# A change to a kernel

A Trainium2 kernel in Tile. Each change is traced through the code before it is run; then its result is given, and at the end why.

## The inputs

From the reference program:

~~~python
D_MODEL = 1024
BATCH = 1
SEQ = 512
DEPTH = 1
HG_HEADS = 8
HG_DK = 128
HG_DV = D_MODEL // HG_HEADS
HG_CHUNK = 32
NSA_HEADS = 8
NSA_GROUPS = 2
NSA_REP = NSA_HEADS // NSA_GROUPS
NSA_DK = 128
NSA_DV = 128
CMP_BLOCK = 32
CMP_STRIDE = 16
CMP_HIDDEN = 128
SLC_BLOCK = 64
SLC_TOPK = 16
WINDOW = 512
Q_BLOCK = 64
FORCE_SCORE = 1e4
REL_BUCKETS = 32
REL_MAX_DIST = 128
N_GROUPS = 4
EXP_PER_GROUP = 8
N_EXPERTS = N_GROUPS * EXP_PER_GROUP
TOPK_IN_GROUP = 2
D_EXPERT = D_MODEL // 2
MOE_BLOCK = 128
ALPHA = (2 * DEPTH) ** 0.25
BETA = (8 * DEPTH) ** -0.25
SPLITS = (HG_HEADS * HG_DK, HG_HEADS * HG_DK, HG_HEADS * HG_DV, HG_HEADS * HG_DV,
          NSA_HEADS * NSA_DK,
          NSA_GROUPS * NSA_DK, NSA_GROUPS * NSA_DV,
          NSA_GROUPS * NSA_DK, NSA_GROUPS * NSA_DV,
          NSA_GROUPS * NSA_DK, NSA_GROUPS * NSA_DV,
          3 * NSA_HEADS, D_MODEL, D_MODEL)
D_IN = sum(SPLITS)
ATTN_HEADS = 8
HEAD_DIM = 64
ATTN_WIDTH = ATTN_HEADS * HEAD_DIM
def setup_inputs(seed=0):
    out = dict(first_inputs(seed))
    for name, value in second_inputs(seed + 1).items():
        if name != "x":
            out[name + "_2"] = value
    return out
def setup_inputs(seed=0):
    import zlib
    import numpy as np
    out = dict(_drawn_inputs(seed))
    spreads = {}
    factors = {'b_in': 5.132,
     'hg_lb_logits': 3.791,
     'hg_norm_w': 4.41,
     'cmp_pos_k': 8.0,
     'cmp_w1_k': 3.522,
     'cmp_b1_k': 8.0,
     'cmp_w2_k': 3.661,
     'cmp_pos_v': 5.787,
     'cmp_b1_v': 8.0,
     'rel_bias': 2.907,
     'router_grp_b': 8.0,
     'router_exp_b': 5.01,
     'norm_mix_g_2': 8.0,
     'norm_ffn_g_2': 5.503,
     'norm_final_g_2': 2.893,
     'b_fgate_2': 8.0,
     'b_router_group_2': 8.0,
     'b_router_expert_2': 8.0}
    for name, (base, spread) in spreads.items():
        noise = np.random.default_rng([zlib.crc32(name.encode()), seed]).standard_normal(out[name].shape)
        drawn = base * np.exp(spread * noise) if base else spread * noise
        out[name] = __import__('jax').numpy.asarray(drawn.astype(out[name].dtype))
    for name, factor in factors.items():
        out[name] = (out[name] * factor).astype(out[name].dtype)
    return out
~~~

## The kernel

This version passes the check below. Parts that the changes do not touch are left out, as marked.

~~~python
import math
from contextlib import ExitStack
import numpy as np
import concourse.bass as bass
import concourse.tile as tile
from concourse import mybir
F32 = mybir.dt.float32
F32R = mybir.dt.float32r
BF16 = mybir.dt.bfloat16
U8 = mybir.dt.uint8
I32 = mybir.dt.int32
AF = mybir.ActivationFunctionType
ALU = mybir.AluOpType
AX = mybir.AxisListType
PSUM = bass.MemoryType.PSUM
DRAM = bass.MemoryType.DRAM
P = 128
T = 512
TB = 4
D = 1024
KC = 8
NH = 8
NE = 32
# ... lines 24 to 30 left out
CAP = 64
ALPHA = 2.0 ** 0.25
NEG = -1e30
BW = 928
# ... lines 35 to 44 left out
C_THR = 656
C_N = 664
# ... lines 47 to 89 left out
    def add(self, stack, n, side="right"):
# ... lines 91 to 103 left out
    def __call__(self, stack, bufs=1, side="left", space=None):
# ... lines 105 to 109 left out
def body(tc, I, out, dbg=None):
    nc = tc.nc
    V, S, G, PE, SY = nc.vector, nc.scalar, nc.gpsimd, nc.tensor, nc.sync
    dbg = dbg or {}
    pool = _Pools(tc)
    uid = [0]
    def tl(pl, shape, dt=F32, tag=None, bufs=None):
        uid[0] += 1
        kw = {} if bufs is None else {"bufs": bufs}
        return pl.tile(list(shape), dt, tag=tag, name=f"{tag}_{uid[0]}", **kw)
    def f(ap):
        return ap.bitcast(F32)
    top = ExitStack()
    with top:
# ... lines 124 to 132 left out
        cst = tl(cp, [P, C_N], tag="cst")
# ... lines 134 to 142 left out
        ln1c = tl(cp, [P, 16], tag="ln1c")
# ... lines 144 to 148 left out
        modx = tl(cp, [P, 4, 16], tag="modx")
        big = pool(top)
        acc_ = tl(big, [P, TB * D], tag="acc")
        acc = acc_.rearrange("p (t d) -> p t d", t=TB)
        o_f = acc_.rearrange("p (k t) -> p k t", k=KC)
        hi_ = tl(big, [P, TB * D], F32R, tag="hi")
        lo_ = tl(big, [P, TB * D], F32R, tag="lo")
        h_hi, h_lo = [t.rearrange("p (k t) -> p k t", k=KC) for t in (hi_, lo_)]
        hh, hl = [t.rearrange("p (t d) -> p t d", t=TB) for t in (hi_, lo_)]
        def act(out_, in_, fn, bias=None, scale=1.0, accum=None):
            kw = {} if accum is None else {"accum_out": accum}
            S.activation(out_, in_, fn, bias=zero_c[:in_.shape[0]] if bias is None else bias, scale=scale, **kw)
        def split(hi, lo, src, he=None, le=None):
            if he is None:
                S.copy(hi, src)
            else:
                he.tensor_copy(hi, src)
            (le or V).tensor_tensor(lo, src, f(hi), op=ALU.subtract)
# ... lines 167 to 169 left out
        def row(pl, src_ap, n, tag, bufs=None):
# ... lines 171 to 173 left out
        def modrow(pl, b, i, tag, bufs=None):
# ... lines 175 to 188 left out
        def proj_t(o, w, c0, xh, xl, m=P):
# ... lines 190 to 192 left out
        def load_split(wp, src, le=None, width=256, pieces=1, defer=False):
# ... lines 194 to 199 left out
            def go(k):
# ... lines 201 to 204 left out
            for t_ in todo:
                t_()
            return hi, lo
        def finish_stats(pl, st, tagp):
            mv = tl(pl, [P, 2], tag=tagp + "mv")
            rs = tl(pl, [P, 1], tag=tagp + "rs")
            V.bn_aggr(mv, st)
            rsqrt_pool(rs, mv[:, 1:2], 1e-5, 1)
            return mv[:, 0:1], rs
        def stats(pl, xt, tagp):
            st = tl(pl, [P, 2, 6], tag=tagp + "st")
            for i in range(2):
                V.bn_stats(st[:, i, :], xt[:, 512 * i:512 * i + 512])
            return finish_stats(pl, st, tagp)
        def rms(pl, xt, tagp):
            ss = tl(pl, [P, 2], tag=tagp + "ss")
            scr = tl(pl, [P, D], tag="rscr", bufs=1)
            act(scr, xt, AF.Square, accum=ss[:, 0:1])
            G.tensor_scalar(ss[:, 0:1], ss[:, 0:1], 1.0 / D, 1e-6, op0=ALU.mult, op1=ALU.add)
            G.tensor_tensor(ss[:, 1:2], ss[:, 0:1], mhalf[:, 0:1], op=ALU.pow)
            return ss[:, 1:2]
        def dump(name, hi, lo):
            if name in dbg:
                with ExitStack() as es:
                    dp = pool(es)
                    for k in range(KC):
                        t_ = tl(dp, [P, T], tag="dbgt")
                        td = t_ if len(hi.shape) == 3 else t_.rearrange("p (t j) -> p t j", t=TB)
                        V.tensor_add(td, f(hi[:, k]), f(lo[:, k]))
                        SY.dma_start(dbg[name][:, k, :], t_)
        def router_w(pl, ws, bs):
            w = tl(pl, [P, KC, 36], tag="rw", bufs=1)
            b = tl(pl, [P, 36], tag="rb", bufs=1)
            for ap, c0, n in ws:
                SY.dma_start(w[:, :, c0:c0 + n], ap.rearrange("(k p) f -> p k f", p=P))
            for ap, c0, n in bs:
                SY.dma_start(b[:, c0:c0 + n], ap.partition_broadcast(P))
# ... lines 242 to 268 stand in the diff
            if ln is None:
                return wf, b2
            centre()
            b3 = const(ln[:, 8:16], wf, "rb3")
            V.tensor_tensor(wf, wf, wide(ln[:, 0:8]), op=ALU.mult)
            centre()
            return wf, b2, b3
        class Route:
            def __init__(self, lgt, bank):
                def t_(shape, tag, dt=F32):
                    return tl(rp, shape, dt, tag="r_" + tag, bufs=1)
                self.lgt, self.bank = lgt, bank
                self.t = {k: t_([P, TB, n], k) for k, n in (("ge", 4), ("og", 4), ("ex", 4), ("sel", 8), ("ae", 8),
                                                            ("o1", 8), ("o2", 8), ("pick", 8), ("wv", NE))}
                self.c = {k: t_([P, TB], k) for k in ("gm", "gi", "m1", "i1", "m2", "i2", "gp", "e2", "w1")}
                self.t4 = t_([P, TB, 4, 8], "t4")
                self.rb = t_([P, TB, NE], "rb", BF16)
# ... lines 286 to 323 stand in the diff
                o = self.bank("tr")
                for tb in range(a, b):
                    for t2 in range(tb + 1):
                        PE.matmul(o[:, NE * tb:NE * tb + NE], tri[:, 0:P] if t2 == tb else tri[:, P:2 * P], self.rb[:, t2, :],
                                  start=t2 == 0, stop=t2 == tb)
                V.scalar_tensor_tensor(rt[:, ts], o[:, NE * a:NE * b].rearrange("p (t e) -> p t e", t=n), 1.0, self.rb[:, ts],
                                       op0=ALU.add, op1=ALU.mult)
                if "posm" in dbg and b == TB:
                    SY.dma_start(dbg["posm"], rt)
            def weights(self, a, b):
                n = b - a
                t, c = self.t, {k: v[:, a:b] for k, v in self.c.items()}
                ts = slice(a, b)
                def bc(x, m):
# ... lines 338 to 363 stand in the diff
                            cst[:, C_IO64:C_IO64 + CAP].unsqueeze(1).unsqueeze(1).to_broadcast(w), op=ALU.is_equal)
        def gather_k(o, d, hs, k, tbs, first=True, last=True):
            for tb in tbs:
                for i, h in enumerate(hs):
                    PE.matmul(o, h[:, tb, k * P:(k + 1) * P], d[:, tb, :],
                              start=first and tb == 0 and i == 0, stop=last and tb == TB - 1 and i == 1)
        def slot_weights(d, wlx, o, n, pl):
# ... lines 371 to 373 left out
                    PE.matmul(o[:, 4 * pp:4 * pp + 4], d[:, tb, P * pp:P * pp + P],
                              wlx[:, tb, 2 * pp:2 * pp + 2, :].rearrange("p e l -> p (e l)"),
                              start=tb == 0, stop=tb == TB - 1)
            for j in range(2):
                hf = slice(CAP * j, CAP * j + CAP)
# ... lines 379 to 407 stand in the diff
                self.w = [w.rearrange("(q b) d f -> q b d f", b=4) for w in (w1, w3, w2)]
                self.F, self.FC = F, F // P
                self.wpool, self.more = wpool, more
                self.jobs = [j for p_ in range(NPAIR) for j in self.thunks(self.static(p_), wpool, p_)]
                self.tiles = {}
# ... lines 413 to 416 left out
            def emit(self, n):
                while self.done < min(n, len(self.jobs)):
                    self.jobs[self.done](self.tiles)
                    self.done += 1
            def thunks(self, get, wpool, key, half=1):
                def kview(ap):
                    return ap.rearrange("(k p) f -> p k f", p=P)
                def mk(nm, j, s_, shape, parts):
                    def go(d):
                        t = tl(wpool, shape, tag="w")
                        for dst, src in parts:
                            SY.dma_start(dst(t), src())
                        d[key, nm, j, s_] = t
                    return go
# ... lines 431 to 433 left out
                if F == 512:
                    for i, nm in enumerate("gu"):
                        for s_ in range(KC // kg):
                            for j in range(2):
                                out_.append(mk(nm, j, s_, [P, kg, F], [
# ... lines 439 to 452 left out
                for s_ in range(self.FC // kd):
                    for j in range(2):
                        out_.append(mk("d", j, s_, [P, kd, D], [
                            (lambda t: t, lambda j=j, s_=s_: kview(get(2, j))[:, kd * s_:kd * s_ + kd, :])]))
                return out_
            def run(self, hs, acc, grow, side, lead):
# ... lines 459 to 461 left out
                with es:
# ... lines 463 to 469 left out
                    def gather(pmx, wlx, pl, n):
                        w = n * CAP
                        d = tl(pl, [P, TB, w], F32R, tag="D")
                        onehot(d, pmx, n)
                        xT = tl(pl, [P, KC, w], tag="xT")
                        kb = 512 // w
                        for k2 in range(KC // kb):
                            o = bk("gu").rearrange("p (k s) -> p k s", k=kb)
                            for kk in range(kb):
                                gather_k(o[:, kk], d, hs, kb * k2 + kk, range(TB))
                            (S.copy if k2 % 2 else V.tensor_copy)(xT[:, kb * k2:kb * k2 + kb, :], o)
                        return d, xT, slot_weights(d, wlx, bk("m"), n, rp if n == 4 else pl)
                    def gateup(ga, pp, ws, key, half=1, last=False):
                        kg = 4 // half
                        d, xT, wsl = ga
                        mp = mpx[0]
                        def spread(DT=None):
                            o = bk("m")
                            for tb in range(TB):
                                PE.matmul(o[:, tb * P:(tb + 1) * P], d[:, tb, P * pp:P * pp + P], identr, start=True, stop=True)
                            if DT is None:
# ... lines 491 to 497 stand in the diff
                            for k in range(KC):
                                for j in range(2):
                                    c0 = P * pp + CAP * j
                                    w = ws[key, "gu"[i] if big_ else "gu", j, k // kg][:, k % kg]
                                    PE.matmul(gu[i][CAP * j:CAP * j + CAP], xT[:, k, c0:c0 + CAP],
                                              w if big_ else w.rearrange("p i f -> p (i f)"), start=k == 0, stop=k == KC - 1)
# ... lines 504 to 510 stand in the diff
                        if last:
                            self.wpool.n += -self.wpool.n % len(self.wpool.s)
                            kt = [tl(self.wpool, [P, 4, 512], tag="w").bitcast(F32R) for _ in range(2)]
                            DT = DT(kt[0][:, 0, :])
                        o = bk("m")
                        for k in range(FC):
                            PE.transpose(o[:, k * P:(k + 1) * P], sg[:, k * P:(k + 1) * P], ident)
                        few = half > 1 or big_
                        gT = tl(mp, [P, FC, P], tag="gy" if few else "gT", bufs=1)
                        S.copy(gT, o[:, 0:F].rearrange("p (k t) -> p k t", k=FC))
# ... lines 521 to 529 left out
                        def scale(n):
                            sl = slice(512 * n, 512 * n + 512)
                            yh, yl = ys[n] = [kt[n][:, 1 + i, :] if last else
                                              tl(mp, [P, 512], F32R, tag=t, bufs=1 if few else 4) for i, t in enumerate(("yh", "yl"))]
                            yt = tl(mp, [P, 512], tag="gy" if few else "yt", bufs=1 if few else 2)
                            V.tensor_tensor(yt, os_[n], grow[:, sl], op=ALU.mult)
                            split(yh, yl, yt, le=le)
                        def comb(tb, n, bk=bk, cb=cb):
                            sl = slice(512 * n, 512 * n + 512)
                            o = bk(cb)
                            PE.matmul(o, DT[:, tb * P:(tb + 1) * P], ys[n][0], start=True, stop=False)
                            PE.matmul(o, DT[:, tb * P:(tb + 1) * P], ys[n][1], start=False, stop=True)
                            V.tensor_add(acc[:, tb, sl], acc[:, tb, sl], o)
                        if few and not last:
                            for n in range(2):
                                scale(n)
# ... lines 546 to 555 left out
                    with ExitStack() as ls:
# ... lines 557 to 561 left out
                        with tc.For_i(0, n, 1) as it:
# ... lines 563 to 570 left out
                            with tc.For_i(0, NQUAD, 1) as iq:
# ... lines 572 to 577 left out
                                for pp in range(2):
# ... lines 579 to 586 left out
                                    st = gateup(gl, 0, ws, "x", 4)
# ... lines 588 to 597 left out
                    st, late = gu_(0), None
                    for p_ in range(NPAIR):
# ... lines 600 to 603 left out
                        late = cm
                        st = nx
# ... lines 606 to 612 left out
        def bank(tag="pj"):
            return tl(ps, [P, 512], tag=tag, bufs=BANKS[tag])
# ... lines 615 to 668 left out
        def win(c0, n=256):
# ... lines 670 to 929 left out
        with ExitStack() as es:
# ... lines 931 to 1052 left out
            def qproj(h):
# ... lines 1054 to 1061 left out
                bias = tl(ns, [P, BW], tag="bias")
# ... lines 1063 to 1065 left out
            def scores(h, br, qs):
                g = h // 4
                qf, qh, ql, bias = qs
# ... lines 1069 to 1099 left out
            def cmp_scores(h, qs):
                g = h // 4
                qf, qh, ql, bias = qs
# ... lines 1103 to 1106 left out
                cs = tl(ns, [P, 4, 32], tag="cs")
# ... lines 1108 to 1112 left out
                V.tensor_reduce(cx[:, 4:8], cs, axis=AX.X, op=ALU.add)
                V.reciprocal(cx[:, 8:12], cx[:, 4:8])
                V.tensor_mul(cx[:, 8:12], cx[:, 8:12], gate[:, :, 3 * h])
                V.tensor_mul(cx[:, 8:12], cx[:, 8:12], cst[:, C_RM:C_RM + 4])
                V.tensor_tensor(cs, cs, cx[:, 8:12].unsqueeze(2).to_broadcast([P, 4, 32]), op=ALU.mult)
                return cs
            def cmp_values(h, cs, op):
                tp = bank("up")
                PE.transpose(tp[:, 0:P], cs.rearrange("p r n -> p (r n)"), ident)
# ... lines 1122 to 1127 left out
            for h in range(NH):
                sc1 = scores(h, 1, qs)
                cs = cmp_scores(h, qs)
# ... lines 1131 to 1133 left out
                if nq is not None:
                    sc0 = scores(h + 1, 0, nq)
                values(h, 1, sc1, op)
                cmp_values(h, cs, op)
                S.copy(o_f[:, h, :], op)
# ... lines 1139 to 1141 left out
        rp = pool(top)
        gp = pool(top)
        rt = tl(rp, [P, TB, NE], tag="rt")
        wl = tl(rp, [P, TB, NE, 2], F32R, tag="wl")
        nex = tl(rp, [P, 2], I32, tag="nex")
        mg_hi, mg_lo = [t.rearrange("p (t k j) -> p k t j", t=TB, k=KC) for t in (hi_, lo_)]
        rows = pool(rx, side="right")
        g1 = modrow(rows, 0, 2, "g1")
        lg_ = row(rows, I["ln1_g"][0], D, "lg")
# ... lines 1151 to 1156 stand in the diff
            def merge(k, t):
                m1 = tl(br, [P, T], tag="m1", bufs=3)
                SY.dma_start(m1, m1d[k])
                V.tensor_add(t, t, m1)
                t = t.rearrange("p (t j) -> p t j", t=TB)
                split(mg_hi[:, k], mg_lo[:, k], t)
# ... lines 1163 to 1165 left out
        slots = _Slots(pool, wx, NA1)
        wp2 = pool(rx, side="right")
        lt = pool(rx, bufs=2, side="right")
        wo = []
        for c in range(4):
            cs = slice(256 * c, 256 * c + 256)
            pl, n = (wp, "") if c < 2 else (wp2, c)
# ... lines 1173 to 1200 stand in the diff
            else:
                V.bn_stats(st1[:, tb, c0 // 2, :], y)
        def A(tb):
# ... lines 1204 to 1294 stand in the diff
        hres = pool(hx, side="right")
        g2 = modrow(hres, 0, 5, "g2")
        moe1.emit(NA1 + NB1)
        pa.close()
        comb1 = moe1.run((hh, hl), acc, g2, "right", ld1)
# ... lines 1300 to 1302 left out
        BANKS = {"pj": 2, "tr": 2, "up": 2, "o": 2}
# ... lines 1304 to 1312 left out
        with ExitStack() as es:
            g_hi, g_lo = h_hi, h_lo
            def win2(c0, n=256, **kw):
                return load_split(wp, I["w_in_2"][0, :, c0:c0 + n], width=264, **kw)
            wv = []
            with ExitStack() as e2:
                rows = pool(e2)
                s3 = pool(e2, bufs=2)
                lg_ = row(rows, I["ln2_g"][0], D, "lg2")
                lb_ = row(rows, I["ln2_b"][0], D, "lb2")
                wv = [win2(1024 + 256 * c, 256 + 8 * c, le=G, pieces=8, defer=True) for c in range(2)]
                parts = [p_ for w in wv for p_ in w[2]]
                shm = modrow(rows, 1, 0, "shm")
                scm = modrow(rows, 1, 1, "scm")
                st, mv, rs, xn, tps = {}, {}, {}, {}, {}
# ... lines 1328 to 1343 left out
                def modulate(tb, shift):
                    xn[tb] = tl(s3, [P, D], tag="xn")
                    for n in range(2):
                        sl = slice(512 * n, 512 * n + 512)
# ... lines 1348 to 1532 left out
        with ExitStack() as es:
# ... lines 1534 to 1536 left out
            for c in range(4):
                cs = slice(256 * c, 256 * c + 256)
# ... lines 1539 to 1543 left out
            rows = pool(es)
            lt = pool(es, bufs=1)
            scol = modx[:, 3, 0:8]
            gtm = modrow(rows, 1, 2, "gtm")
            shf = modrow(rows, 1, 3, "shf")
            scf = modrow(rows, 1, 4, "scf")
            wre = I["w_router_expert_2"][0]
            bre = I["b_router_expert_2"][0]
            rw = router_w(rows, [(I["w_router_group_2"][0], 0, 4)] + [(wre[g], 4 + 8 * g, 8) for g in range(4)],
                          [(I["b_router_group_2"][0], 0, 4)] + [(bre[g], 4 + 8 * g, 8) for g in range(4)])
            wf, rb2 = fold_router(lt, rw, scol, modx[:, 2, 8:16], bank)
            lgt = tl(rp, [P, TB, 36], tag="lgt")
            r2 = Route(lgt, bank)
            ss4 = tl(lt, [P, TB, 4], tag="ss4")
            r3 = tl(lt, [P, TB, 2], tag="r3")
            scr = tl(lt, [P, 256], tag="scr")
            ys, hT, lg2 = {}, {}, {}
            def W(tb, c):
                o = bank(("pj", "up", "o")[c % 3] if tb < TB - 1 else "pj")
                proj_n(o[:, 0:256], (w_hi, w_lo), 256 * c, 256 * c + 256, c_hi, c_lo, tb)
                return o
            def E(tb, c, o):
                if c == 0:
                    ys[tb] = tl(lt, [P, D], tag="y4", bufs=2)
                cs = slice(256 * c, 256 * c + 256)
                x3 = acc[:, tb, cs]
                V.tensor_tensor(ys[tb][:, cs], o[:, 0:256], gtm[:, cs], op=ALU.mult)
                V.tensor_add(x3, x3, ys[tb][:, cs])
                act(scr, x3, AF.Square, accum=ss4[:, tb, c:c + 1])
            def turn_(tb, c, n):
                if c == 0:
                    hT[tb] = tl(lt, [P, KC, P], tag="hTr", bufs=1)
                tp = bank("tr")
                for k in range(2 * n):
                    kk = 2 * c + k
                    PE.transpose(tp[:, k * P:(k + 1) * P], acc[:, tb, kk * P:(kk + 1) * P], ident)
                S.copy(hT[tb][:, 2 * c:2 * c + 2 * n, :], tp[:, 0:2 * n * P].rearrange("p (k t) -> p k t", k=2 * n))
            def R(tb):
                V.tensor_reduce(r3[:, tb, 0:1], ss4[:, tb, :], axis=AX.X, op=ALU.add)
                G.tensor_scalar(r3[:, tb, 0:1], r3[:, tb, 0:1], 1.0 / D, 1e-6, op0=ALU.mult, op1=ALU.add)
# ... lines 1584 to 1602 stand in the diff
            with tc.manual_schedule(engines={V.engine, G.engine, PE.engine}):
                prev = None
                for tb in range(TB):
                    for c in range(4):
                        o = W(tb, c)
                        if prev:
                            t_, c_, o_ = prev
                            E(t_, c_, o_)
                            if c_ == 1:
# ... lines 1612 to 1638 stand in the diff
        hx = ExitStack()
        hres = pool(hx, side="right")
        gtf = modrow(hres, 1, 5, "gtf")
        moe2 = Moe(I["w_expert_gate_2"][0].rearrange("g e d f -> (g e) d f"), I["w_expert_up_2"][0].rearrange("g e d f -> (g e) d f"),
                   I["w_expert_down_2"][0].rearrange("g e f d -> (g e) f d"), 256, wpool, NW2, NC2)
        pb.close()
        comb2 = moe2.run((hh, hl), acc, gtf, "right", ld2)
        hx.close()
        with ExitStack() as es:
            ps = pool(es, space=PSUM)
            lt = pool(es, bufs=2)
            nf = row(lt, I["norm_final_g_2"], D, "nf", bufs=1)
            for tb in range(TB):
                y = acc[:, tb, :]
                for n in range(2):
                    comb2(tb, n, bank, "o")
                rs = rms(lt, y, "r3")
                o = tl(lt, [P, D], tag="of")
                V.scalar_tensor_tensor(o, y, rs, nf, op0=ALU.mult, op1=ALU.mult)
# ... lines 1658 to 1660 left out
_INS = [
    "x", "c", "ada_w", "ada_b", "w_in", "b_in", "hg_lb_logits", "hg_norm_w", "cmp_pos_k", "cmp_w1_k", "cmp_b1_k",
    "cmp_w2_k", "cmp_pos_v", "cmp_w1_v", "cmp_b1_v", "cmp_w2_v", "rel_bias", "w_br_hg", "w_br_nsa", "w_out",
    "ln1_g", "ln1_b", "router_grp_w", "router_grp_b", "router_exp_w", "router_exp_b", "exp_w1", "exp_w3",
# ... lines 1665 to 1668 left out
def kernel(**inputs):
    import concourse.bacc as bacc
    from concourse.bass_utils import run_bass_kernel_spmd
    nc = bacc.Bacc("TRN2", target_bir_lowering=False, num_devices=1)
    data = {name: np.ascontiguousarray(inputs[name]) for name in _INS}
# ... lines 1674 to 1683 left out
~~~

## The check

Each version is built for the chip and then run in the instruction-level simulator with its race detector on. The run must end, and the outputs must be finite and agree with the reference within bounds. A version can fail by a data race, a semaphore race, a deadlock, NaN or inf, wrong values, a read of memory that it has not written, or a refusal by the build. The simulator fills memory that was never written with NaN and refuses most reads of bytes that still belong to an earlier tile. Tile gives a tile its slot at its first write; tiles of one tag take their slots in the order in which the code first writes them, while other ready work may be reordered; a deadlock over slots is found when the kernel is built.

## Change 1, to the kernel above

~~~diff
--- before.py
+++ after.py
@@ -242,27 +242,28 @@
             return w, b
         def fold_router(pl, rw, scol, shcol, bank, ln=None):
             w, b = rw
-            wf = tl(pl, [P, KC, 36], tag="rwf", bufs=1)
-            shb = tl(pl, [P, KC, P], tag="hTr", bufs=1)
+            wf, t = [tl(pl, [P, KC, 36], tag=n, bufs=1) for n in ("rwf", "rwt")]
+            ones = tl(pl, [P, P], tag="ones", bufs=1)
+            t1 = tl(pl, [P, 36], tag="rw1", bufs=1)
+            V.memset(ones, 1.0)
             def wide(c):
                 return c.unsqueeze(2).to_broadcast([P, KC, 36])
+            def total(x):
+                V.tensor_reduce(t1, x.rearrange("p k n -> p n k"), axis=AX.X, op=ALU.add)
+                o = bank("tr")
+                PE.matmul(o[:, 0:36], ones, t1, start=True, stop=True)
+                return o[:, 0:36]
             def const(col, w_, tag, plus=None):
-                V.tensor_copy(shb, col.unsqueeze(2).to_broadcast([P, KC, P]))
-                o = bank("tr")
-                for k in range(KC):
-                    PE.matmul(o[:, 0:36], shb[:, k, :], w_[:, k, :], start=k == 0, stop=k == KC - 1)
+                V.tensor_tensor(t, w_, wide(col), op=ALU.mult)
+                o = total(t)
                 r = tl(pl, [P, 36], tag=tag, bufs=1)
                 if plus is None:
-                    V.tensor_copy(r, o[:, 0:36])
+                    V.tensor_copy(r, o)
                 else:
-                    V.tensor_tensor(r, o[:, 0:36], plus, op=ALU.add)
+                    V.tensor_tensor(r, o, plus, op=ALU.add)
                 return r
             def centre():
-                o = bank("tr")
-                V.memset(shb[:, 0, :], 1.0)
-                for k in range(KC):
-                    PE.matmul(o[:, 0:36], shb[:, 0, :], wf[:, k, :], start=k == 0, stop=k == KC - 1)
-                V.scalar_tensor_tensor(wf, o[:, 0:36].unsqueeze(1).to_broadcast([P, KC, 36]), -1.0 / D, wf,
+                V.scalar_tensor_tensor(wf, total(wf).unsqueeze(1).to_broadcast([P, KC, 36]), -1.0 / D, wf,
                                        op0=ALU.mult, op1=ALU.add)
             V.tensor_tensor(wf, w, wide(scol), op=ALU.mult)
             b2 = const(shcol, w, "rb2", b)
@@ -286,38 +287,35 @@
             def first_max(self, l, io, n, a, b, m, e, ix, o):
                 m, ix = self.c[m][:, a:b], self.c[ix][:, a:b]
                 e, o = self.t[e][:, a:b], self.t[o][:, a:b]
-                V.tensor_reduce(m, l, axis=AX.X, op=ALU.max)
+                yield lambda: V.tensor_reduce(m, l, axis=AX.X, op=ALU.max)
                 if b - a == 1:
-                    e, o, l, io = e[:, 0], o[:, 0], l[:, 0], io[:, 0]
-                    V.scalar_tensor_tensor(e, l, m, io, op0=ALU.is_equal, op1=ALU.mult)
-                    V.tensor_reduce(ix, e, axis=AX.X, op=ALU.min)
-                    V.tensor_scalar(o, io, ix, None, op0=ALU.is_equal)
+                    yield lambda: V.scalar_tensor_tensor(e[:, 0], l[:, 0], m, io[:, 0], op0=ALU.is_equal, op1=ALU.mult)
+                    yield lambda: V.tensor_reduce(ix, e, axis=AX.X, op=ALU.min)
+                    yield lambda: V.tensor_scalar(o[:, 0], io[:, 0], ix, None, op0=ALU.is_equal)
                     return
                 w = [P, b - a, n]
-                V.tensor_tensor(e, l, m.unsqueeze(2).to_broadcast(w), op=ALU.is_equal)
-                V.tensor_tensor(e, e, io, op=ALU.mult)
-                V.tensor_reduce(ix, e, axis=AX.X, op=ALU.min)
-                V.tensor_tensor(o, io, ix.unsqueeze(2).to_broadcast(w), op=ALU.is_equal)
+                yield lambda: V.tensor_tensor(e, l, m.unsqueeze(2).to_broadcast(w), op=ALU.is_equal)
+                yield lambda: V.tensor_tensor(e, e, io, op=ALU.mult)
+                yield lambda: V.tensor_reduce(ix, e, axis=AX.X, op=ALU.min)
+                yield lambda: V.tensor_tensor(o, io, ix.unsqueeze(2).to_broadcast(w), op=ALU.is_equal)
             def step(self, a, b):
                 n = b - a
-                t, c = self.t, self.c
+                t = self.t
                 ts = slice(a, b)
                 lg, le = self.lgt[:, ts, 0:4], self.lgt[:, ts, 4:36].rearrange("p t (g e) -> p t g e", g=4)
                 ig = cst[:, C_IG:C_IG + 4].unsqueeze(1).to_broadcast([P, n, 4])
                 ie = cst[:, C_IE:C_IE + 8].unsqueeze(1).to_broadcast([P, n, 8])
-                self.first_max(lg, ig, 4, a, b, "gm", "ge", "gi", "og")
-                t4 = self.t4[:, ts]
+                yield from self.first_max(lg, ig, 4, a, b, "gm", "ge", "gi", "og")
+                t4, sel, pick = self.t4[:, ts], t["sel"][:, ts], t["pick"][:, ts]
                 og4 = t["og"][:, ts].unsqueeze(3).to_broadcast([P, n, 4, 8])
-                V.tensor_tensor(t4, le, og4, op=ALU.mult)
-                sel = t["sel"][:, ts]
-                V.tensor_reduce(sel, t4.rearrange("p t g e -> p t e g"), axis=AX.X, op=ALU.add)
-                self.first_max(sel, ie, 8, a, b, "m1", "ae", "i1", "o1")
-                V.scalar_tensor_tensor(sel, t["o1"][:, ts], -3e38, sel, op0=ALU.mult, op1=ALU.add)
-                self.first_max(sel, ie, 8, a, b, "m2", "ae", "i2", "o2")
-                pick = t["pick"][:, ts]
-                V.tensor_add(pick, t["o1"][:, ts], t["o2"][:, ts])
-                V.tensor_tensor(self.rb[:, ts].rearrange("p t (g e) -> p t g e", g=4), og4,
-                                pick.unsqueeze(2).to_broadcast([P, n, 4, 8]), op=ALU.mult)
+                yield lambda: V.tensor_tensor(t4, le, og4, op=ALU.mult)
+                yield lambda: V.tensor_reduce(sel, t4.rearrange("p t g e -> p t e g"), axis=AX.X, op=ALU.add)
+                yield from self.first_max(sel, ie, 8, a, b, "m1", "ae", "i1", "o1")
+                yield lambda: V.scalar_tensor_tensor(sel, t["o1"][:, ts], -3e38, sel, op0=ALU.mult, op1=ALU.add)
+                yield from self.first_max(sel, ie, 8, a, b, "m2", "ae", "i2", "o2")
+                yield lambda: V.tensor_add(pick, t["o1"][:, ts], t["o2"][:, ts])
+                yield lambda: V.tensor_tensor(self.rb[:, ts].rearrange("p t (g e) -> p t g e", g=4), og4,
+                                              pick.unsqueeze(2).to_broadcast([P, n, 4, 8]), op=ALU.mult)
             def rank(self, a, b):
                 n = b - a
                 ts = slice(a, b)
@@ -338,26 +336,34 @@
                     return x.unsqueeze(2).to_broadcast([P, n, m])
                 ex, o1, o2, wv = [t[k][:, ts] for k in ("ex", "o1", "o2", "wv")]
                 gp_, e2, w1 = c["gp"], c["e2"], c["w1"]
-                V.tensor_tensor(ex, self.lgt[:, ts, 0:4], bc(c["gm"], 4), op=ALU.subtract)
+                yield lambda: V.tensor_tensor(ex, self.lgt[:, ts, 0:4], bc(c["gm"], 4), op=ALU.subtract)
+                yield lambda: V.tensor_sub(e2, c["m2"], c["m1"])
                 act(ex, ex, AF.Exp)
-                V.tensor_reduce(gp_, ex, axis=AX.X, op=ALU.add)
-                V.reciprocal(gp_, gp_)
-                V.tensor_sub(e2, c["m2"], c["m1"])
                 act(e2, e2, AF.Exp)
-                V.tensor_scalar(w1, e2, 1.0, None, op0=ALU.add)
-                V.reciprocal(w1, w1)
-                V.tensor_mul(w1, w1, gp_)
-                V.tensor_mul(e2, e2, w1)
-                V.tensor_tensor(o1, o1, bc(w1, 8), op=ALU.mult)
-                V.tensor_tensor(o2, o2, bc(e2, 8), op=ALU.mult)
-                V.tensor_add(o1, o1, o2)
-                V.tensor_tensor(wv.rearrange("p t (g e) -> p t g e", g=4),
-                                t["og"][:, ts].unsqueeze(3).to_broadcast([P, n, 4, 8]),
-                                o1.unsqueeze(2).to_broadcast([P, n, 4, 8]), op=ALU.mult)
+                yield lambda: V.tensor_reduce(gp_, ex, axis=AX.X, op=ALU.add)
+                yield lambda: V.tensor_scalar(w1, e2, 1.0, None, op0=ALU.add)
+                yield lambda: V.tensor_tensor(w1, w1, gp_, op=ALU.mult)
+                yield lambda: V.reciprocal(w1, w1)
+                yield lambda: V.tensor_mul(e2, e2, w1)
+                yield lambda: V.tensor_tensor(o1, o1, bc(w1, 8), op=ALU.mult)
+                yield lambda: V.tensor_tensor(o2, o2, bc(e2, 8), op=ALU.mult)
+                yield lambda: V.tensor_add(o1, o1, o2)
+                yield lambda: V.tensor_tensor(wv.rearrange("p t (g e) -> p t g e", g=4),
+                                              t["og"][:, ts].unsqueeze(3).to_broadcast([P, n, 4, 8]),
+                                              o1.unsqueeze(2).to_broadcast([P, n, 4, 8]), op=ALU.mult)
+                yield lambda: V.tensor_copy(wl[:, ts, :, 0], wv)
+                yield lambda: V.tensor_tensor(wl[:, ts, :, 1], wv, f(wl[:, ts, :, 0]), op=ALU.subtract)
                 if "wv" in dbg and b == TB:
                     SY.dma_start(dbg["wv"], t["wv"])
-                V.tensor_copy(wl[:, ts, :, 0], wv)
-                V.tensor_tensor(wl[:, ts, :, 1], wv, f(wl[:, ts, :, 0]), op=ALU.subtract)
+        def weave(*gens):
+            gens = list(gens)
+            while gens:
+                for g in list(gens):
+                    st = next(g, None)
+                    if st is None:
+                        gens.remove(g)
+                    else:
+                        st()
         def onehot(d, pm, n):
             w = [P, pm.shape[1], n, CAP]
             V.tensor_tensor(d.rearrange("p t (e s) -> p t e s", e=n), pm.unsqueeze(3).to_broadcast(w),
@@ -379,29 +385,35 @@
                 V.tensor_reduce(wsl[hf, 0:n // 2], o[hf, 0:2 * n].rearrange("p (a j l) -> p a j l", j=2, l=2)[:, :, j, :],
                                 axis=AX.X, op=ALU.add)
             return wsl
+        def late(n, go):
+            for _ in range(n):
+                yield lambda: None
+            yield go
         class Lead:
             def __init__(self, hs, banks):
                 self.hs = hs
                 self.d = tl(gp, [P, TB, 4 * CAP], F32R, tag="D")
                 self.o = [b.rearrange("p (k s) -> p k s", k=2) for b in banks]
-            def feed(self, a, b):
+            def hot(self, a, b):
                 onehot(self.d[:, a:b], rt[:, a:b, 0:4], 4)
-                for k in range(KC):
+            def feed(self, a, b, k0=0, k1=KC):
+                for k in range(k0, k1):
                     gather_k(self.o[k // 2][:, k % 2], self.d, self.hs, k, range(a, b), k % 2 == 0, k % 2 == 1)
-            def end(self, bank, weights):
+            def end(self):
                 self.xT = tl(gp, [P, KC, 4 * CAP], tag="xT")
                 for k2 in range(4):
-                    (S.copy if k2 % 2 else V.tensor_copy)(self.xT[:, 2 * k2:2 * k2 + 2, :], self.o[k2])
+                    S.copy(self.xT[:, 2 * k2:2 * k2 + 2, :], self.o[k2])
+            def passes(self, bank):
                 pm = tl(rp, [P, 1], tag="pm", bufs=1)
-                V.tensor_reduce(pm, rt.rearrange("p t e -> p (t e)"), axis=AX.X, op=ALU.max)
+                th = tl(rp, [1, 8], tag="th", bufs=1)
                 o = bank("tr")
+                yield lambda: V.tensor_reduce(pm, rt.rearrange("p t e -> p (t e)"), axis=AX.X, op=ALU.max)
                 PE.transpose(o[0:1, 0:P], pm, ident)
-                V.tensor_reduce(pm[0:1], o[0:1, 0:P], axis=AX.X, op=ALU.max)
-                th = tl(rp, [1, 8], tag="th", bufs=1)
-                V.tensor_scalar(th, cst[0:1, C_THR:C_THR + 8], pm[0:1], None, op0=ALU.is_le)
-                V.tensor_reduce(pm[0:1], th, axis=AX.X, op=ALU.add)
-                V.tensor_copy(nex[0:1, 0:1], pm[0:1])
-                weights()
+                yield lambda: V.tensor_reduce(pm[0:1], o[0:1, 0:P], axis=AX.X, op=ALU.max)
+                yield lambda: V.tensor_scalar(th, cst[0:1, C_THR:C_THR + 8], pm[0:1], None, op0=ALU.is_le)
+                yield lambda: V.tensor_reduce(pm[0:1], th, axis=AX.X, op=ALU.add)
+                yield lambda: V.tensor_copy(nex[0:1, 0:1], pm[0:1])
+            def slots(self, bank):
                 return self.d, self.xT, slot_weights(self.d, wl, bank("tr"), 4, rp)
         class Moe:
             def __init__(self, w1, w3, w2, F, wpool, npre, more=0):
@@ -491,7 +503,6 @@
                                 DT = tl(mp, [P, T], F32R, tag="DT", bufs=None if half > 1 else 2 if big_ else 3)
                             S.copy(DT, o)
                             return DT
-                        DT = spread if last else spread()
                         sg = tl(mp, [P, F], tag="sgm")
                         gu = [bk("gu") for _ in range(F // 256)]
                         for i in range(F // 256):
@@ -504,7 +515,7 @@
                         ga_, up_ = gu if big_ else (gu[0][:, 0:F], gu[0][:, F:2 * F])
                         act(sg, ga_, AF.Silu)
                         V.scalar_tensor_tensor(sg, sg, wsl[:, pp:pp + 1], up_, op0=ALU.mult, op1=ALU.mult)
-                        return DT, sg
+                        return spread if last else spread(), sg
                     def finish(st, ws, key, half=1, le=G, last=False):
                         DT, sg = st
                         mp = mpx[0]
@@ -1151,6 +1162,9 @@
         lb_ = row(rows, I["ln1_b"][0], D, "lb")
         sh2 = modrow(rows, 0, 3, "sh2")
         sc2 = modrow(rows, 0, 4, "sc2")
+        rw = router_w(rows, [(I["router_grp_w"][0], 0, 4), (I["router_exp_w"][0], 4, 32)],
+                      [(I["router_grp_b"][0], 0, 4), (I["router_exp_b"][0], 4, 32)])
+        wf, rb2, rb3 = fold_router(rows, rw, modx[:, 1, 0:8], modx[:, 0, 8:16], bank, ln1c)
         with ExitStack() as es:
             br = pool(es)
             bp = pool(es, bufs=8)
@@ -1173,28 +1187,26 @@
             lo, hi = [tl(pl, [P, KC, 256], F32R, tag=f"{t}{n}", bufs=None if n else 2) for t in ("wlo", "whi")]
             r = tl(wp, [P, KC, 256], tag="raw", bufs=2)
             SY.dma_start(r, I["w_out"][0, :, cs].rearrange("(k p) f -> p k f", p=P))
-            V.tensor_tensor(r, r, g1[:, cs].unsqueeze(1).to_broadcast([P, KC, 256]), op=ALU.mult)
             split(hi, lo, r)
             wo.append((hi, lo))
         for tb in range(TB):
             SY.dma_start(acc[:, tb, :], I["x"][0, tb * P:(tb + 1) * P, :])
-        rw = router_w(lt, [(I["router_grp_w"][0], 0, 4), (I["router_exp_w"][0], 4, 32)],
-                      [(I["router_grp_b"][0], 0, 4), (I["router_exp_b"][0], 4, 32)])
-        wf, rb2, rb3 = fold_router(lt, rw, modx[:, 1, 0:8], modx[:, 0, 8:16], bank, ln1c)
         lgt = tl(rp, [P, TB, 36], tag="lgt")
         r1 = Route(lgt, bank)
         moe1 = Moe(I["exp_w1"][0], I["exp_w3"][0], I["exp_w2"][0], 512, slots, NA1, NC1)
         st1 = tl(lt, [P, TB, 4, 6], tag="st1", bufs=1)
         ml, hT, mr, h2s, lg1 = {}, {}, {}, {}, {}
-        def W(tb, c0, n=2):
-            o = bank()
+        def W(tb, c0, n=2, o=None):
+            o = bank() if o is None else o
             for c in range(c0, c0 + n):
                 proj_n(o[:, 256 * (c % 2):256 * (c % 2) + 256], wo[c], 0, 256, mg_hi, mg_lo, tb)
             return o
         def E(tb, c0, o, n=2):
             cs = slice(256 * c0, 256 * (c0 + n))
             y = acc[:, tb, cs]
-            V.scalar_tensor_tensor(y, y, ALPHA, o[:, 256 * (c0 % 2):256 * (c0 % 2 + n)], op0=ALU.mult, op1=ALU.add)
+            t = tl(lt, [P, 512], tag="yo")[:, 0:256 * n]
+            V.tensor_tensor(t, o[:, 256 * (c0 % 2):256 * (c0 % 2 + n)], g1[:, cs], op=ALU.mult)
+            V.scalar_tensor_tensor(y, y, ALPHA, t, op0=ALU.mult, op1=ALU.add)
             if n == 1 or tb == TB - 1:
                 for c in range(c0, c0 + n):
                     V.bn_stats(st1[:, tb, c, :], acc[:, tb, 256 * c:256 * c + 256])
@@ -1204,91 +1216,130 @@
             ml[tb] = finish_stats(lt, st1[:, tb] if tb == TB - 1 else st1[:, tb, 0:2], "l2")
         def turn_(tb, c0, n=2):
             if c0 == 0:
-                hT[tb] = tl(lt, [P, KC, P], tag="hTr", bufs=1)
+                hT[tb] = tl(rows, [P, KC, P], tag="hTr", bufs=1)
             tp = bank("tr")
             for k in range(2 * n):
                 kk = 2 * c0 + k
                 PE.transpose(tp[:, k * P:(k + 1) * P], acc[:, tb, kk * P:(kk + 1) * P], ident)
             S.copy(hT[tb][:, 2 * c0:2 * c0 + 2 * n, :], tp[:, 0:2 * n * P].rearrange("p (k t) -> p k t", k=2 * n))
         def L(tb):
-            lg1[tb] = o = bank("tr")
+            o = bank("tr")
             for k in range(KC):
                 PE.matmul(o[:, 0:36], hT[tb][:, k, :], wf[:, k, :], start=k == 0, stop=k == KC - 1)
+            V.scalar_tensor_tensor(lgt[:, tb, :], o[:, 0:36], ml[tb][1], rb3, op0=ALU.mult, op1=ALU.add)
         def Y(tb):
             y = acc[:, tb, :]
             mu, rs = ml[tb]
-            V.scalar_tensor_tensor(lgt[:, tb, :], lg1[tb][:, 0:36], rs, rb3, op0=ALU.mult, op1=ALU.add)
             V.scalar_tensor_tensor(y, y, mu, lg_, op0=ALU.subtract, op1=ALU.mult)
             V.scalar_tensor_tensor(y, y, rs, lb_, op0=ALU.mult, op1=ALU.add)
             if "x1" in dbg:
                 SY.dma_start(dbg["x1"][tb * P:(tb + 1) * P, :], y)
-            mr[tb] = stats(lt, y, "l3")
-        def H(tb, parts=1, le=G):
-            y = acc[:, tb, :]
+        def B(tb):
+            mr[tb] = stats(lt, acc[:, tb, :], "l3")
+        def M(tb):
+            V.scalar_tensor_tensor(lgt[:, tb, :], lgt[:, tb, :], mr[tb][1], rb2, op0=ALU.mult, op1=ALU.add)
+        los = {}
+        def lo_(tb, eng=G, n=9):
+            for sl, h2 in los[tb][:n]:
+                yield lambda: eng.tensor_tensor(hl[:, tb, sl], h2, f(hh[:, tb, sl]), op=ALU.subtract)
+            del los[tb][:n]
+        def rest_of(tb, h2, sl, last):
+            S.copy(hh[:, tb, sl], h2)
+            los.setdefault(tb, []).insert(0, (sl, h2))
+            if last:
+                S.mul(acc[:, tb, :], acc[:, tb, :], ALPHA)
+            if "h2" in dbg:
+                SY.dma_start(dbg["h2"][tb * P:(tb + 1) * P, sl], h2)
+        def H(tb, n=D):
+            sl = slice(0, n)
             mu, rs = mr[tb]
-            V.scalar_tensor_tensor(lgt[:, tb, :], lgt[:, tb, :], rs, rb2, op0=ALU.mult, op1=ALU.add)
-            h2 = tl(lt, [P, D], tag="h2")
-            n = D // parts
-            for i in range(parts):
-                sl = slice(n * i, n * i + n)
-                V.scalar_tensor_tensor(h2[:, sl], y[:, sl], mu, sc2[:, sl], op0=ALU.subtract, op1=ALU.mult)
-                V.scalar_tensor_tensor(h2[:, sl], h2[:, sl], rs, sh2[:, sl], op0=ALU.mult, op1=ALU.add)
-                split(hh[:, tb, sl], hl[:, tb, sl], h2[:, sl], le=le)
-            S.mul(y, y, ALPHA)
-            if "h2" in dbg:
-                SY.dma_start(dbg["h2"][tb * P:(tb + 1) * P, :], h2)
+            h2 = tl(lt, [P, D], tag="h2")[:, sl]
+            yield lambda: V.scalar_tensor_tensor(h2, acc[:, tb, sl], mu, sc2[:, sl], op0=ALU.subtract, op1=ALU.mult)
+            yield lambda: V.scalar_tensor_tensor(h2, h2, rs, sh2[:, sl], op0=ALU.mult, op1=ALU.add)
+            rest_of(tb, h2, sl, True)
+        def Ha(tb, a, b):
+            sl = slice(a, b)
+            mu, rs = mr[tb]
+            nm = tl(lt, [P, 1], tag="nm")
+            V.scalar_tensor_tensor(nm, mu, -1.0, rs, op0=ALU.mult, op1=ALU.mult)
+            h2 = tl(lt, [P, D], tag="h2")[:, sl]
+            act(h2, acc[:, tb, sl], AF.Identity, bias=nm, scale=rs)
+            G.tensor_tensor(h2, h2, sc2[:, sl], op=ALU.mult)
+            G.tensor_tensor(h2, h2, sh2[:, sl], op=ALU.add)
+            rest_of(tb, h2, sl, a == 0)
         with tc.manual_schedule(engines={V.engine, G.engine, PE.engine}):
-            o00 = W(0, 0)
-            o10 = W(1, 0)
+            o00, o10 = W(0, 0, 1), W(1, 0, 1)
+            W(0, 1, 1, o00)
+            W(1, 1, 1, o10)
             E(0, 0, o00)
+            E(1, 0, o10)
+            o01 = W(0, 2, 1)
             turn_(0, 0)
-            o01 = W(0, 2)
-            E(1, 0, o10)
-            o11 = W(1, 2)
+            W(0, 3, 1, o01)
+            o11 = W(1, 2, 1)
             E(0, 2, o01)
             A(0)
             turn_(0, 2)
+            Y(0)
             L(0)
+            B(0)
             turn_(1, 0)
-            o20 = W(2, 0)
+            W(1, 3, 1, o11)
+            o20 = W(2, 0, 1)
             E(1, 2, o11)
             A(1)
-            Y(0)
+            M(0)
+            weave(H(0))
             turn_(1, 2)
+            Y(1)
             L(1)
-            o21 = W(2, 2)
+            weave(lo_(0))
+            W(2, 1, 1, o20)
+            o21 = W(2, 2, 1)
             E(2, 0, o20)
-            Y(1)
+            B(1)
             turn_(2, 0)
-            H(0)
-            o30 = W(3, 0)
+            W(2, 3, 1, o21)
+            M(1)
+            weave(H(1))
+            o30 = W(3, 0, 1)
             E(2, 2, o21)
             A(2)
-            H(1)
+            weave(lo_(1))
             turn_(2, 2)
+            Y(2)
             L(2)
+            B(2)
+            W(3, 1, 1, o30)
             o31 = W(3, 2, 1)
             E(3, 0, o30)
-            Y(2)
+            M(2)
+            Ha(2, 0, D)
             turn_(3, 0)
             o32 = W(3, 3, 1)
-            H(2)
-            r1.step(0, 3)
             E(3, 2, o31, 1)
-            turn_(3, 2, 1)
-            E(3, 3, o32, 1)
+            weave(r1.step(0, 3), late(8, lambda: E(3, 3, o32, 1)))
             A(3)
-            turn_(3, 3, 1)
+            weave(lo_(2))
+            turn_(3, 2)
             L(3)
             r1.rank(0, 3)
             ld = Lead((hh, hl), [bank("up"), bank("up"), bank("o"), bank()])
+            ld.hot(0, 3)
             ld.feed(0, 3)
             Y(3)
-            H(3, 2)
-            r1.step(3, 4)
+            B(3)
+            M(3)
+            Ha(3, D // 2, D)
+            weave(r1.step(3, 4), H(3, D // 2), late(8, lambda: weave(lo_(3, V, 1))))
+            weave(lo_(3))
             r1.rank(3, 4)
-            ld.feed(3, 4)
-            ld1 = ld.end(bank, lambda: r1.weights(0, TB))
+            ld.hot(3, 4)
+            ld.feed(3, 4, 0, 2)
+            weave(ld.passes(bank), r1.weights(0, 4))
+            ld.feed(3, 4, 2)
+            ld.end()
+            ld1 = ld.slots(bank)
         rx.close()
         hx = ExitStack()
         slots.add(hx, NB1)
@@ -1584,19 +1635,22 @@
                 G.tensor_tensor(r3[:, tb, 1:2], r3[:, tb, 0:1], mhalf[:, 0:1], op=ALU.pow)
                 if "x3" in dbg:
                     SY.dma_start(dbg["x3"][tb * P:(tb + 1) * P, :], acc[:, tb, :])
-            def L(tb):
-                lg2[tb] = o = bank("tr")
-                for k in range(KC):
+            def L(tb, k0=0, k1=KC):
+                if k0 == 0:
+                    lg2[tb] = bank("tr")
+                o = lg2[tb]
+                for k in range(k0, k1):
                     PE.matmul(o[:, 0:36], hT[tb][:, k, :], wf[:, k, :], start=k == 0, stop=k == KC - 1)
+            def M(tb):
+                V.scalar_tensor_tensor(lgt[:, tb, :], lg2[tb][:, 0:36], r3[:, tb, 1:2], rb2, op0=ALU.mult, op1=ALU.add)
             def H(tb, parts=1):
                 rs = r3[:, tb, 1:2]
-                V.scalar_tensor_tensor(lgt[:, tb, :], lg2[tb][:, 0:36], rs, rb2, op0=ALU.mult, op1=ALU.add)
                 y = ys[tb]
                 n = D // parts
                 for i in range(parts):
                     sl = slice(n * i, n * i + n)
-                    V.scalar_tensor_tensor(y[:, sl], acc[:, tb, sl], rs, scf[:, sl], op0=ALU.mult, op1=ALU.mult)
-                    V.tensor_add(y[:, sl], y[:, sl], shf[:, sl])
+                    yield lambda: V.scalar_tensor_tensor(y[:, sl], acc[:, tb, sl], rs, scf[:, sl], op0=ALU.mult, op1=ALU.mult)
+                    yield lambda: V.tensor_add(y[:, sl], y[:, sl], shf[:, sl])
                     split(hh[:, tb, sl], hl[:, tb, sl], y[:, sl], le=G)
                 if "h4" in dbg:
                     SY.dma_start(dbg["h4"][tb * P:(tb + 1) * P, :], y)
@@ -1612,27 +1666,34 @@
                                 turn_(t_, 0, 2)
                             elif t_ == TB - 1 and c_ == 2:
                                 turn_(t_, 2, 1)
+                                L(t_, 0, 6)
                             elif c_ == 3:
                                 R(t_)
                                 turn_(t_, 2, 2)
                                 L(t_)
                         if c == 1 and tb:
-                            H(tb - 1)
-                            if tb == TB - 1:
-                                r2.step(0, 3)
+                            M(tb - 1)
+                            weave(H(tb - 1))
+                        if tb == TB - 1 and c == 2:
+                            weave(r2.step(0, 3))
                         prev = tb, c, o
                 E(3, 3, o)
                 R(3)
                 turn_(3, 3, 1)
-                L(3)
+                L(3, 6)
                 r2.rank(0, 3)
                 ld = Lead((hh, hl), [bank("up"), bank("up"), bank("o"), bank("o")])
+                ld.hot(0, 3)
                 ld.feed(0, 3)
-                H(3, 2)
-                r2.step(3, 4)
+                M(3)
+                weave(r2.step(3, 4), H(3, 2), r2.weights(0, 3))
                 r2.rank(3, 4)
-                ld.feed(3, 4)
-                ld2 = ld.end(bank, lambda: r2.weights(0, TB))
+                ld.hot(3, 4)
+                ld.feed(3, 4, 0, 2)
+                weave(ld.passes(bank), r2.weights(3, 4))
+                ld.feed(3, 4, 2)
+                ld.end()
+                ld2 = ld.slots(bank)
         rx.close()
         wx = ExitStack()
         wpool = _Slots(pool, wx, NW2)
~~~

### Trace

1. Hunks in order.
   - `fold_router`: `shb` (tag hTr) is replaced by `rwt`, `ones` and `rw1`. One matmul per total, on a "tr" bank.
   - `first_max`, `step`, `weights`: become generators of lambdas, driven by the new `weave`.
   - `Lead`: split into `hot`, `feed(k0,k1)`, `end`, `passes`, `slots`.
   - `gateup`: `spread()` moves to the return.
   - Phase 1: router fold moves to `rows`; g1 moves from `wo` into `E` (tag "yo"). W goes by halves; `B`, `M`, `lo_`, `Ha` are new; hTr goes into `rows`.
   - Phase 2: `L(tb,k0,k1)`, `M`, a generator `H`, weights in two parts.

2. `fold_router`. `t1` reduces `"p k n -> p n k"` to [128,36]. `ones` is set by `V.memset(ones, 1.0)` before the first matmul, so o[m,n] is the sum over p and k, on every partition. The old eight matmuls gave the same sum. `centre` still multiplies by -1/D. The operands are fp32 SBUF and the output is 36 columns of one bank. `t` is written by `V.tensor_tensor(t, w_, wide(col))` before `total(t)` reads it. Each "tr" tile is read by V before the next one is needed.

3. Moved call. `rw` is written by `router_w` just above; `modx` and `ln1c` are declared far earlier. Whether `BANKS` at that point holds "tr" is in left-out lines. `bank` itself is defined earlier.

4. Generators: do late-bound lambdas pick up wrong variables? `weave` runs `st()` right after `next`, so in `for sl, h2 in los[tb][:n]: yield lambda` each lambda runs before the loop variable moves. In `weights` the two `act` calls are traced at the third `next`, after the `ex` and `e2` lambdas have run. Algebra: w1 = (1+e2)·sum, then reciprocal, which equals the old 1/(1+e2)·1/sum. e2·w1 follows.

5. Name `lo_`: the new `def lo_` rebinds the tile variable of `body`. `h_lo`, `hl` and `mg_lo` are all taken before it. Printed later lines use only `hl` and `h_lo`. `late` as a function is shadowed only inside `run`, where it is a local assigned first.

6. Phase 1 "pj" banks, taking two slots.
   - o00 and o10 fill both; E(0,0) and E(1,0) free them. o01 and o11 follow.
   - o20 needs o01, freed by `E(0, 2, o01)` earlier in V order. o21 needs o11, freed by E(1,2). o30 needs o20 (E(2,0)), o31 needs o21 (E(2,2)), o32 needs o30 (E(3,0)).
   - Each E's matmuls precede it in PE order, so no cycle forms.
   - Halves of one bank: W(0,0,1) finishes columns 0:256 before W(0,1,1,o00) writes 256:512. The Trainium skill's PSUM page says a first matmul clears bits and not data, so the finished half survives.

7. Shared bytes: `mg` block t and `hh[:, t]` are the same 1024 columns. H(0) comes after W(0,3), H(1) after W(1,3), Ha(2) after W(2,3), and both tb=3 halves after W(3,3). No W reads overwritten data.

8. "h2" (lt, 2 slots): H(0), H(1), Ha(2), Ha(3), H(3). Ha(2) needs lo_(0), emitted before; Ha(3) needs lo_(1), emitted after A(2); H(3) needs lo_(2), emitted after A(3). `los[3]`: Ha inserts (512:1024), then H inserts (0:512) in front when it is exhausted in round 3. The `late(8, ...)` entry runs in round 9, so `lo_(3, V, 1)` takes the first half, and the closing `weave(lo_(3))` takes the other. Every `hl` byte is written before `ld.feed(3, 4, 0, 2)`.

9. Order of values.
   - `L` needs `ml[tb]`, made by `A` before it in all four blocks. `turn_` reads acc before `Y` rewrites it. `M(0..2)` precedes step(0,3), and M(3) precedes step(3,4). E(3,3) is emitted in the weave, before A(3) and turn_(3,2).
   - `Ha`: nm = -mu·rs, Identity gives rs·y - mu·rs, then G multiplies sc2 and adds sh2. All SBUF, and the same value as `H`. For Ha(3) `a == 0` is false, so acc is scaled only by H(3), after both reads.
   - g1 in `E`: o·g1 + ALPHA·y is the same as folding g1 into the weight.
   - hTr has one slot; each turn_(tb+1,0) follows L(tb).
   - "l2" and "l3" have two slots; by the third, the first is fully read.

10. `Lead`: `gather_k` with k%2==0 starts at tb=0, and odd k overwrites cleared columns. feed(3,4,0,2) and feed(3,4,2) together cover k 0 to 7 once. `end` follows both. `passes`: pm is reduced before the transpose, then th and nex in chain, after both ranks. `weights` precedes `slots`, which reads `wl`.

11. `return spread if last else spread(), sg` parses as a pair. `DT` is taken later than before, and its readers are unchanged. `d` and `pp` in the closure are not rebound in the printed lines.

12. Phase 2, "tr" with 2 slots. At (3,3), turn_(3,2,1), then `L(t_, 0, 6)` opens lg2[3]; hT chunks 0 to 5 exist by then. Then turn_(3,3,1), `L(3, 6)` and rank(0,3) come before `M(3)` reads lg2[3]. Does rank need lg2[3]'s slot? Strict rotation would give A = lg2[3], B = turn, A = rank, and M(3) is behind rank in V order: a cycle. With slots from a free pool at first write, rank takes B once turn's `S.copy` has read it, and nothing waits on lg2[3]. The slot rule is a free pool, so the cycle does not close. The old code had only one tile between, so it gives no evidence either way.

13. Remaining phase 2: M(tb-1) follows L(tb-1), traced at c=0. ys has two slots, and H(tb-1) runs before E(tb+1,0). weights(0,3) touches rows 0:3 while step(3,4) touches row 3, and rank(0,3) has already consumed `rb`.

14. Space: `rows` grows by about 8.6 KiB (hTr 4096, three 1152-byte tiles, small ones); `lt` loses about 6.7 KiB and gains "yo" at 4 KiB. The total cannot be formed, since pool sizes are left out.

15. Weighing: values and orders all trace to equal results. The riskiest new access is rank's "tr" tile while lg2[3] is open; turn's `S.copy(hT[tb]...)` frees the other slot and closes it. Unseen space is the remaining doubt. A pass is expected.

Verdict before the run: it passes the check (chance of passing: 75 in 100).

### Result

The version passed the check.

## Why change 1 passed

A near version read memory that it had not written, or went out of bounds:

~~~text
RuntimeError: Attempt to read data for sbuf tensor r_m2_2058_11496 (id: 1319) accessed memory that's potentially conflicting with
  - r_m2_933_5679 (line 119, 
~~~

From that version to this one (the hunks that bear on the fault; 6 others are left out):

~~~diff
--- before.py
+++ after.py
@@ -1648,5 +1676,5 @@
                             weave(H(tb - 1))
                         if tb == TB - 1 and c == 2:
-                            weave(r2.step(0, 3), r2.weights(0, 3))
+                            weave(r2.step(0, 3))
                         prev = tb, c, o
                 E(3, 3, o)
@@ -1659,5 +1687,5 @@
                 ld.feed(0, 3)
                 M(3)
-                weave(r2.step(3, 4), H(3, 2))
+                weave(r2.step(3, 4), H(3, 2), r2.weights(0, 3))
                 r2.rank(3, 4)
                 ld.hot(3, 4)
~~~

The easiest place to break was the write-before-read order between two woven generators of the second `Route`. `weave` gives each generator one turn per round. `weights` reads `c["m2"]` in its second lambda, `V.tensor_sub(e2, c["m2"], c["m1"])`, so in round 2. `step(0, 3)` writes m1 in its 8th lambda and m2 in its 14th (five of `first_max`, t4, sel, five more, the -3e38 mask, then the m2 maximum).

The near version had `weave(r2.step(0, 3), r2.weights(0, 3))`, so the read came twelve rounds before the write. The `r_m2` tag has one buffer, and an unwritten `r_m2_2058` was read where the bytes belonged to `r_m2_933`, likely the first Route's tile. The message names that pair.

In this version `weave(r2.step(0, 3))` runs alone to its end. The weights are woven later, in `weave(r2.step(3, 4), H(3, 2), r2.weights(0, 3))`: columns 0:3 are already written, and `step(3, 4)` touches column 3 only. `r2.weights(3, 4)` follows that weave. The first phase is safe likewise: `r1.weights(0, 4)` follows both r1 steps. The deciding rule is the code's round order together with the checker's refusal in the message.

On a chip. No chip run of this version is shown, and a pass in the simulator leaves that open.

The trace in hindsight. The forecast was right. Step 13 comes closest: rows 0:3 are disjoint from row 3. It does not state that `step(0, 3)` must finish m1 and m2 before `weights` reads them in round 2, so the real risk is closed only partly. Step 15 names another place, the "tr" banks, as riskiest.

Step 14, "grows by about 8.6 KiB", is false: hTr 4096, three tiles of 1152, ones 512 and four of 144, each padded to 160, make 8704 bytes, 8.5 KiB.

Step 6's "taking two slots" rests on left-out lines for the first phase; the printed `BANKS` with "pj" 2 is assigned later. Steps 3 and 14 also left unseen lines open. The pass settles the space doubt, the "tr" doubt of step 12 and the unseen bank table for this build.

To carry over. When straight-line code becomes generators advanced in turn, count the round in which each one first reads a tile and the round in which its partner first writes it; a consumer may be woven with a producer only for columns already written by the round in which it reads them.
